# A change to a kernel

A Trainium2 kernel in raw Bass. Each change is traced through the code before it is run; then its result is given, and at the end why.

## The inputs

From the reference program:

~~~python
D_MODEL = 1024
BATCH = 1
SEQ = 512
DEPTH = 1
HEAD_DIM = 64
A_HEADS = 8
A_KV = 2
A_GROUP = A_HEADS // A_KV
A_WINDOW = 128
B_HEADS = 8
B_KV = 2
B_GROUP = B_HEADS // B_KV
CMP_LEN = 32
CMP_STRIDE = 16
CMP_HIDDEN = 256
SLC_LEN = 64
SLC_TOPK = 16
B_WINDOW = 512
Q_BLOCK = 128
REL_BUCKETS = 32
REL_MAX_EXACT = 16
REL_MAX_DIST = 128
PEER_HEADS = 8
PEER_KEYS = 128
PEER_EXPERTS = PEER_KEYS * PEER_KEYS
PEER_QDIM = 256
PEER_HALF = PEER_QDIM // 2
PEER_TOPK = 16
PEER_CHUNK = 128
PLE_DIM = 256
EPS = 1e-6
A_QW = A_HEADS * HEAD_DIM
A_KVW = A_KV * HEAD_DIM
B_QW = B_HEADS * HEAD_DIM
B_KVW = B_KV * HEAD_DIM
IN_SPLIT_SIZES = (A_QW, A_KVW, A_KVW, B_QW, B_KVW, B_KVW, B_KVW, B_KVW, B_KVW, B_KVW, 3 * B_HEADS, 2 * D_MODEL)
IN_COLS = sum(IN_SPLIT_SIZES)
kernel_name = "hybrid_swa_nsa_peer_block"
_drawn_inputs = setup_inputs
def setup_inputs(seed: int = 0) -> dict:
    key = jax.random.key(seed)
    ks = jax.random.split(key, 32)
    f32 = jnp.float32
    def nrm(k, shape, scale):
        return jax.random.normal(k, shape, f32) * scale
    L, D = DEPTH, D_MODEL
    return {
        'x': nrm(ks[0], (BATCH, SEQ, D), 1.0),
        'p': nrm(ks[1], (DEPTH, BATCH, SEQ, PLE_DIM), 1.0),
        'g_mix': 1.0 + nrm(ks[2], (L, D), 0.05),
        'w_in': nrm(ks[3], (L, D, IN_COLS), D ** -0.5),
        'a_sink': nrm(ks[4], (L, A_KV, A_GROUP), 0.5),
        'rel_bias': nrm(ks[5], (REL_BUCKETS, A_HEADS + B_HEADS), 0.5),
        'cmp_pos': nrm(ks[6], (L, CMP_LEN, HEAD_DIM), 0.1),
        'cmp_k_w1': nrm(ks[7], (L, CMP_LEN * HEAD_DIM, CMP_HIDDEN), (CMP_LEN * HEAD_DIM) ** -0.5),
        'cmp_k_w2': nrm(ks[8], (L, CMP_HIDDEN, HEAD_DIM), CMP_HIDDEN ** -0.5),
        'cmp_v_w1': nrm(ks[9], (L, CMP_LEN * HEAD_DIM, CMP_HIDDEN), (CMP_LEN * HEAD_DIM) ** -0.5),
        'cmp_v_w2': nrm(ks[10], (L, CMP_HIDDEN, HEAD_DIM), CMP_HIDDEN ** -0.5),
        'w_up_a': nrm(ks[11], (L, A_QW, D), A_QW ** -0.5),
        'w_up_b': nrm(ks[12], (L, B_QW, D), B_QW ** -0.5),
        'w_o': nrm(ks[13], (L, D, D), D ** -0.5),
        'g_ffn': 1.0 + nrm(ks[14], (L, D), 0.05),
        'peer_wq': nrm(ks[15], (L, D, PEER_HEADS * PEER_QDIM), D ** -0.5),
        'peer_k1': nrm(ks[16], (L, PEER_KEYS, PEER_HALF), PEER_HALF ** -0.5),
        'peer_k2': nrm(ks[17], (L, PEER_KEYS, PEER_HALF), PEER_HALF ** -0.5),
        'peer_u': nrm(ks[18], (L, PEER_EXPERTS, D), D ** -0.5),
        'peer_v': nrm(ks[19], (L, PEER_EXPERTS, D), 0.5),
        'g_ple': 1.0 + nrm(ks[20], (L, D), 0.05),
        'w_ple_gate': nrm(ks[21], (L, D, D), D ** -0.5),
        'w_ple': nrm(ks[22], (L, PLE_DIM, D), PLE_DIM ** -0.5),
        'g_final': 1.0 + nrm(ks[23], (D,), 0.05),
    }
def setup_inputs(seed=0):
    import zlib
    import numpy as np
    out = dict(_drawn_inputs(seed))
    spreads = {}
    factors = {'a_sink': 6.374, 'g_ple': 6.548}
    for name, (base, spread) in spreads.items():
        noise = np.random.default_rng([zlib.crc32(name.encode()), seed]).standard_normal(out[name].shape)
        drawn = base * np.exp(spread * noise) if base else spread * noise
        out[name] = __import__('jax').numpy.asarray(drawn.astype(out[name].dtype))
    for name, factor in factors.items():
        out[name] = (out[name] * factor).astype(out[name].dtype)
    return out
~~~

## The kernel

This version passes the check below. Parts that the changes do not touch are left out, as marked.

~~~python
import math
from contextlib import ExitStack
import numpy as np
import concourse.bass as bass
from concourse import mybir
D = 1024
S = 512
P = 128
TILES = S // P
KC = D // P
HALF = 512
DH = 64
HEADS = 8
# ... lines 14 to 17 left out
NCMP = S // CMP_STRIDE - CMP_LEN // CMP_STRIDE + 1
LPAIR = CMP_LEN // 2
PK = 128
PH = 8
TK = 16
# ... lines 23 to 27 left out
RUNS = [(0, 1, 16), (1, 1, 8), (2, 1, 5), (3, 1, 4), (4, 1, 3), (5, 3, 2), (8, 8, 1)]
NCAND = sum(na * nb for _, na, nb in RUNS)
LOW_RUNS = [(0, 1, 0, 8), (1, 1, 0, 4), (2, 2, 0, 2), (4, 4, 0, 1)]
HIGH_RUNS = [(0, 1, 8, 16), (1, 1, 4, 8), (2, 1, 2, 5), (3, 1, 2, 4), (4, 1, 1, 3), (5, 3, 1, 2), (8, 8, 0, 1)]
NLOW = sum(na * (b1 - b0) for _, na, b0, b1 in LOW_RUNS)
ROW_LEN = [nb for _, na, nb in RUNS for _ in range(na)]
ROW_START = [sum(ROW_LEN[:r]) for r in range(TK)]
PICK_ORDER = [h * TK + k for h0, h1, k0 in ((0, 4, 0), (4, 8, 0), (0, 8, 8)) for h in range(h0, h1)
              for k in range(k0, k0 + 8)]
# ... lines 37 to 48 left out
NBLK = B_WQ1 + 2 * PH
NPACK = B_UP1 + 2 * PH
RING = 5
SLOTS = 8
NG = 2
DT = (TILES - NG) * P
CHUNKS = PK
SRING = 4
WGRP = 4
WG = DT // WGRP
FIRST_MIX = 62
TURN_AT = 59
# ... lines 61 to 66 stand in the diff
    width = S + P
    out = np.zeros((BUCKETS + 1, width), np.float32)
    for y in range(width):
        dist = y - (P - 1)
        if dist < 0:
            out[BUCKETS, y] = 1.0
            continue
        b = dist
        if dist >= MAX_EXACT:
            b = MAX_EXACT + int(math.log(dist / MAX_EXACT) / math.log(MAX_DIST / MAX_EXACT) * (BUCKETS - MAX_EXACT))
            b = min(b, BUCKETS - 1)
        out[b, y] = 1.0
    return out
def build(nc, a, out):
    f32, i32, u32 = mybir.dt.float32, mybir.dt.int32, mybir.dt.uint32
    ALU, ACT, AX = mybir.AluOpType, mybir.ActivationFunctionType, mybir.AxisListType
    V, T, A, G = nc.vector, nc.tensor, nc.scalar, nc.gpsimd
    ctx = ExitStack()
    with ctx:
        def sb(name, shape, dt=f32):
            return ctx.enter_context(nc.sbuf_tensor(name, shape, dt))
        def sem(name):
            return ctx.enter_context(nc.semaphore(name))
# ... lines 90 to 97 left out
        eidx = sb("eidx", [P, NG * COLS], i32)
        gate = sb("gate", [P, NG * COLS])
        stat = sb("stat", [P, 64])
        dots = sb("dots", [P, NG, COLS])
        wts = sb("wts", [P, NG, COLS])
        relb = sb("relb", [BUCKETS + 1, 2 * HEADS])
        epsc = sb("epsc", [P, 1])
        candno = sb("candno", [P, NCAND])
# ... lines 106 to 108 left out
        def place(start, shape, dt=None):
            n = int(np.prod(shape))
            assert start + n <= ARENA, (start, shape)
# ... lines 112 to 114 left out
            if len(shape) == 2:
                v = v.rearrange("p (a b) -> p a b", a=shape[0])
            if len(shape) == 3:
                v = v.rearrange("p (a b c) -> p a b c", a=shape[0], b=shape[1])
# ... lines 119 to 128 left out
        slots = [place(SL + i * D, [D])[0] for i in range(SLOTS - 2)] + [xs[:, t, :] for t in range(NG, TILES)]
        assert SL + (SLOTS - 2) * D <= XS
        mix_rows = sum(STEP_ROWS[s % len(STEP_ROWS)] for s in range(WG + 1))
        early_sums = EARLY_DOTS + mix_rows - NG * COLS
        low_slots = NG * COLS + -(-early_sums // SLOTS) * SLOTS
        vslots = slots[:SLOTS - 2] + [place(H2 + i * D, [D])[0] for i in range(2)]
        def row_slot(n):
            return (slots if n < low_slots else vslots)[n % SLOTS]
# ... lines 137 to 162 left out
        s12_0, _ = place(2048, [2 * PH, PK])
        s12_1, _ = place(4096, [2 * PH, PK])
# ... lines 165 to 170 left out
        for t in range(2, TILES):
            v, ra = place(ra, [2 * PH, PK])
            s12.append(v)
        assert ra == 64 * DT + KC * S
        hn = [None] * TILES
        for t in (2, 3, 0):
            hn[t], ra = place(ra, [D])
        scr = hn[0]
        vals, idxu = [None] * 2, [None] * 2
        for par in range(2):
            vals[par], ra = place(ra, [2 * PH, TK])
            idxu[par], ra = place(ra, [2 * PH, TK], u32)
        idxf, ra = place(ra, [2 * PH, TK])
        cand, ra = place(ra, [PH, NCAND])
        crest, ra = place(ra, [PH, NCAND])
        cidx, ra = place(ra, [PH, NCAND])
        assert ra <= 112 * DT
        hn[1], _ = place(120 * DT, [D])
# ... lines 189 to 191 left out
        posu, ra = place(ra, [PH, TK], u32)
        posf, ra = place(ra, [PH, TK])
        esel, ra = place(ra, [PH, TK])
# ... lines 195 to 204 left out
        assert ha == XS + NG * D
# ... lines 206 to 216 left out
        psum = ctx.enter_context(nc.psum_tensor("psum", [P, 8, HALF], f32))
        ps = [psum[:, i, :] for i in range(8)]
        dot_rows = [psum[:, 2 * t:2 * t + 2, :].rearrange("p a b -> p (a b)") for t in range(NG)]
# ... lines 220 to 227 left out
        rdram = nc.dram_tensor("bias_rows", (2 * HEADS, S + P), f32, kind="Internal").ap()
# ... lines 229 to 237 left out
        rows_normed = sem("rows_normed")
        rows_turned = sem("rows_turned")
# ... lines 240 to 263 left out
        turned_out_act = sem("turned_out_act")
        turned_out_dve = sem("turned_out_dve")
        values_added = sem("values_added")
        heads_out = sem("heads_out")
        gate_made = sem("gate_made")
        gate_out = sem("gate_out")
        gate_sig = sem("gate_sig")
        up_made = sem("up_made")
        merged = sem("merged")
        wo_ready = sem("wo_ready")
        wo_added = sem("wo_added")
        query_ready = sem("query_ready")
# ... lines 276 to 281 stand in the diff
        row_gathered = [sem(f"row_gathered{b}") for b in range(SLOTS)]
        row_used = sem("row_used")
        rows_stashed = sem("rows_stashed")
        rows_back = sem("rows_back")
        stream_loaded = [sem(f"stream_loaded{i}") for i in range(SRING)]
        split_ready = sem("split_ready")
        dense_gates_ready = sem("dense_gates_ready")
        picks_turned = sem("picks_turned")
        picks_out = sem("picks_out")
        dense_scores = sem("dense_scores")
        dense_gelu = sem("dense_gelu")
        hot1_ready = sem("hot1_ready")
# ... lines 294 to 303 left out
        dot_rows_ready = sem("dot_rows_ready")
# ... lines 305 to 326 left out
        for n_, rh_, br_ in BATCH:
            PAIRS.append(PAIRS[-1] + len(key_tiles(n_, br_)))
# ... lines 329 to 350 left out
            if b < B_WQ1:
                return (wo_block_used, KC + b - B_WO1) if b < B_WQ1 - 1 else (wo_ready, 8)
            return query_ready, PH + (b - B_WQ1) // 2 + 1
        def packed(b):
            if b < B_UP1:
                return b
            if b < B_WQ0:
                return B_UP0 + b - B_UP1
            if b < B_WO1:
                return B_UP1 + b - B_WQ0
            if b < B_WQ1:
# ... lines 362 to 367 stand in the diff
        FIRST_TAIL = 80
        ORDER = (0, 2, 3, 1)
        TURN_BANK = (2, 6, 2, 6)
        EMBED = (0, 4, 0, 4)
        block = ctx.enter_context(nc.Block())
        @block.sync
        def _(sp):
            for t in range(TILES):
                sp.dma_start(xs[:, t, :], a["x"][t * P:(t + 1) * P, :]).then_inc(x_loaded[t], 16)
            sp.dma_start(small[:, :], a["small"]).then_inc(consts_loaded, 16)
            sp.dma_start(relb[0:BUCKETS, :], a["rel_bias"]).then_inc(rel_loaded, 16)
            sp.dma_start(hot[:, :], a["hot"]).then_inc(rel_loaded, 16)
            for b in range(NBLK):
# ... lines 381 to 383 left out
                if b == RING - 1:
# ... lines 385 to 387 left out
                    for h in range(2 * HEADS):
                        w = 2 * P if h < HEADS else S
                        dst = biasA[:, h, :] if h < HEADS else biasB[:, h - HEADS, :]
                        src = bass.AP(tensor=rdram.tensor, offset=h * (S + P), ap=[[1, P], [1, w]])
                        sp.dma_start(dst, src).then_inc(bias_tiles_loaded, 16)
# ... lines 393 to 399 left out
            for i in range(2 * CHUNKS):
# ... lines 401 to 404 left out
                src = a["ut"][i, :, :] if i < CHUNKS else a["vd"][i - CHUNKS, :, :]
                sp.dma_start(stream[:, i % SRING, :], src).then_inc(stream_loaded[i % SRING], 16)
                if i == CHUNKS + SRING - 1:
                    sp.wait_ge(mix_made, WG)
                    for t in range(NG):
                        sp.dma_start(xs[:, t, :], xdram[t, :, :]).then_inc(rows_back, 16)
                if i == CHUNKS + FIRST_TAIL:
                    sp.wait_ge(row_used, low_slots)
                    for t in range(NG, TILES):
                        sp.dma_start(xs[:, t, :], xdram[t, :, :]).then_inc(rows_back, 16)
                piece, off = divmod(i - CHUNKS - TAIL_W, 4)
                if off == 0 and 0 <= piece < KC:
                    sp.wait_ge(values_made, 4 * piece + 4)
                    sp.dma_start(wpg[:, piece, :], a["w_pg"][:, piece, :]).then_inc(consts_loaded, 16)
                if off == 0 and KC <= piece < KC + 2:
# ... lines 420 to 432 left out
        def _(pool):
            G.memset(epsc[:, :], EPS).then_inc(pool_consts_set, 1)
            G.iota(iota[:, :], pattern=[[1, P]], base=0, channel_multiplier=0,
                   allow_small_or_imprecise_dtypes=True).then_inc(pool_consts_set, 1)
            G.memset(ident[:, :], 0.0).then_inc(pool_consts_set, 1)
            G.memset(cmask, 0.0).then_inc(pool_consts_set, 1)
            pool.wait_ge(pool_consts_set, 4)
            G.affine_select(out=ident[:, :], in_=ident[:, :], compare_op=ALU.not_equal, fill=1.0, base=0,
                            pattern=[[-1, P]], channel_multiplier=1).then_inc(pool_consts_set, 1)
            G.affine_select(out=cmask, in_=cmask, compare_op=ALU.is_ge, fill=NEG, base=-(CMP_LEN - 1),
                            pattern=[[P, TILES], [-CMP_STRIDE, NCMP]], channel_multiplier=1).then_inc(pool_consts_set, 1)
            for i, (n, rh, br) in enumerate(BATCH):
                w = NCMP if br == CMP else P * len(key_tiles(n, br))
                pool.wait_ge(scale_ready, i + 1)
                for r in range(REP):
                    last = G.tensor_scalar(sw[:, i % 3, r, 0:w], sw[:, i % 3, r, 0:w],
                                           scl[:, i, r:r + 1], None, ALU.mult)
                last.then_inc(probs_ready, 1)
            def gather(n):
                values, k = divmod(n, NG * COLS)
                col = k // COLS * COLS + PICK_ORDER[k % COLS]
                if n == 0:
                    pool.wait_ge(merged, 2 * KC)
                    pool.wait_ge(experts_known, 1)
                if n == 4 * 8:
                    pool.wait_ge(experts_known, 3)
                if n == COLS:
                    pool.wait_ge(experts_known, 4)
                if n == SLOTS - 2:
                    pool.wait_ge(rows_stashed, 16 * TILES)
                    pool.wait_ge(rows_normed, 2 * TILES)
                if n >= SLOTS:
                    pool.wait_ge(row_used, n - SLOTS + 1)
                if low_slots <= n < low_slots + SLOTS and n % SLOTS >= SLOTS - 2:
                    pool.wait_ge(dense_scores, CHUNKS)
# ... lines 468 to 475 stand in the diff
            def after(ins):
                nac[0] += 1
                ins.then_inc(act_step, 1)
                act.wait_ge(act_step, nac[0])
            act.wait_ge(pool_consts_set, 1)
            def norm_rows(t, col, sq):
                after(A.activation(sq[t], xs[:, t, :], ACT.Square, accum_out=stat[:, col + t:col + t + 1]))
            def first_root(t):
                A.activation(stat[:, 4 + t:5 + t], stat[:, t:t + 1], ACT.Sqrt, scale=1.0 / D,
                             bias=epsc[:, :]).then_inc(rms_ready, 1)
            A.activation(stat[:, 63:64], epsc[:, :], ACT.Sqrt)
# ... lines 487 to 496 left out
            for k in range(KC):
                act.wait_ge(rows_turned, k + 1)
                A.activation(hT[:, k, :], ps[k][:, :], ACT.Copy, scale=gmix[:, k:k + 1]).then_inc(hT_ready, 1)
            for j in range(11):
                act.wait_ge(proj_ready, j + 1)
                q = j < 4 or 5 <= j < 9
                A.activation(qk[:, j, :], ps[j % 8], ACT.Copy, scale=SCALE if q else 1.0).then_inc(proj_out, 1)
            for t in range(TILES):
                act.wait_ge(proj_ready, ZT + t + 1)
                A.activation(vn[:, t, :], ps[(ZT + t) % 8][:, 0:NAT_COLS], ACT.Copy).then_inc(proj_out, 1)
            act.wait_ge(proj_out, 11 + TILES)
            for t in range(TILES):
                last = A.activation(gsig[:, t, :], vn[:, t, 384:408], ACT.Sigmoid)
            last.then_inc(proj_out, 1)
            for kv in range(2):
                act.wait_ge(cmp_hidden_ready, kv + 1)
                for hb in range(2):
                    last = A.activation(gT[:, kv, hb, :], hidden(kv, hb), ACT.Gelu_apprx_tanh)
                last.then_inc(cmp_gelu_ready, 1)
            def pt_evac(i):
                n, rh, br = BATCH[i]
                rowsn = NCMP if br == CMP else P
                for q in range(PAIRS[i], PAIRS[i + 1]):
                    if q % 2 == 0:
# ... lines 521 to 523 left out
                        A.activation(pts[0:rowsn, q % 4, :], ps[5 + q % 2][0:rowsn, :], ACT.Copy).then_inc(turned_out_act, 1)
            for i in range(len(BATCH) + 2):
                if i >= 2:
                    pt_evac(i - 2)
                if i < len(BATCH):
# ... lines 529 to 531 left out
                    if br == SWA:
                        A.activation(esk[:, i, :], esk[:, i, :], ACT.Exp)
                    for r in range(REP):
                        last = A.activation(sw[:, i % 3, r, 0:w], sw[:, i % 3, r, 0:w], ACT.Exp,
                                            bias=nm[:, i, r:r + 1], accum_out=den[:, i, r:r + 1])
                    last.then_inc(exp_ready, 1)
                    if i % 2:
                        m, j = divmod(i // 2, 2)
                        act.wait_ge(gate_made, i // 2 + 1)
                        A.activation(gz[:, :, m, j * HT:(j + 1) * HT], ps[4].rearrange("p (h n) -> p h n", h=2),
                                     ACT.Copy).then_inc(gate_out, 1)
            act.wait_ge(gate_out, 2 * KC)
            for h in range(2):
                for m in range(0, KC, 2):
                    A.activation(gz[:, h, m:m + 2, :], gz[:, h, m:m + 2, :], ACT.Sigmoid).then_inc(gate_sig, 1)
            def peer_norm(t0, t1):
                for t in range(t0, t1):
                    act.wait_ge(wo_added, 2 * t + 2)
                    norm_rows(t, 8, hn)
                    A.activation(stat[:, 12 + t:13 + t], stat[:, 8 + t:9 + t], ACT.Sqrt, scale=1.0 / D,
                                 bias=epsc[:, :]).then_inc(rms_ready, 1)
            def turned_evac(h2T, h):
                for b in range(4):
                    act.wait_ge(rows_turned, KC + 4 * h + b + 1)
                    A.activation(h2T[:, 2 * b:2 * b + 2, :], ps[4 * h + b].rearrange("p (a b) -> p a b", a=2),
                                 ACT.Copy).then_inc(hT_ready, 1)
            def query_evac(h, p):
                act.wait_ge(query_ready, PH * h + p + 1)
                A.activation(qT[:, 2 * p:2 * p + 2, :], ps[4 + p % 2].rearrange("p (a b) -> p a b", a=2),
                             ACT.Copy).then_inc(query_out, 1)
            def score_evac(h, p):
                act.wait_ge(keyscores_ready, PH * h + p + 1)
                for t in range(2):
                    A.activation(s12[2 * h + t][:, 2 * p:2 * p + 2, :],
                                 ps[6 + p % 2][:, t * 2 * PK:(t + 1) * 2 * PK].rearrange("p (a b) -> p a b", a=2),
                                 ACT.Copy).then_inc(keyscores_out, 1)
# ... lines 568 to 573 left out
            def gate_exp(t):
                act.wait_ge(gate_args_ready, t + 1)
                A.activation(gdif[:, t, :], gdif[:, t, :], ACT.Exp).then_inc(gate_exps_ready, 1)
            def tail_norm(o):
                t = ORDER[o]
                act.wait_ge(sum_out, o + 1)
                A.activation(tjunk, xs[:, t, :], ACT.Square, accum_out=stat[:, 16 + t:17 + t]).then_inc(tail_rms, 1)
                act.wait_ge(tail_rms, 2 * o + 1)
                A.activation(stat[:, 32 + t:33 + t], stat[:, 16 + t:17 + t], ACT.Sqrt, scale=1.0 / D, bias=epsc[:, :]).then_inc(tail_rms, 1)
            def tail_gate(o):
                t = ORDER[o]
                act.wait_ge(tail_rrms, o + 1)
                for c in range(2):
                    act.wait_ge(tail_gate_made, 2 * o + c + 1)
                    A.activation(tsig[:, o % 2, c * HALF:(c + 1) * HALF], ps[TURN_BANK[o] + c], ACT.Sigmoid,
                                 scale=stat[:, 36 + t:37 + t]).then_inc(tail_gate_ready, 1)
            def tail_last_norm(o):
                t = ORDER[o]
                act.wait_ge(tail_added, o + 1)
                A.activation(tjunk, xs[:, t, :], ACT.Square, accum_out=stat[:, 20 + t:21 + t]).then_inc(final_rms, 1)
                act.wait_ge(final_rms, 2 * o + 1)
                A.activation(stat[:, 40 + t:41 + t], stat[:, 20 + t:21 + t], ACT.Sqrt, scale=1.0 / D, bias=epsc[:, :]).then_inc(final_rms, 1)
            peer_norm(0, 2)
# ... lines 597 to 602 stand in the diff
            gate_exp(1)
            def gelu_dots(t):
                act.wait_ge(row_used, COLS * (t + 1))
                A.activation(dots[:, t, :], dots[:, t, :], ACT.Gelu_apprx_tanh).then_inc(gelu_ready, 1)
            def dense_activate(c):
                late = WGRP * groups_before(c)
                sc = chunk_scores(c)
                act.wait_ge(dense_scores, c + 1)
                if late:
                    if c - LATE > FIRST_MIX:
                        act.wait_ge(late_applied, c - LATE - FIRST_MIX)
                    last = A.activation(late_gelu[:, c % LATE, 0:late], sc[:, 0:late], ACT.Gelu_apprx_tanh)
                if late < DT:
                    last = A.activation(mixed[:, c, late:DT], sc[:, late:DT], ACT.Gelu_apprx_tanh)
                last.then_inc(dense_gelu, 1)
            def copy_mix(g):
                c0 = first_copied(g)
                act.wait_ge(mix_made, g + 1)
                A.activation(mixed[:, c0:CHUNKS, WGRP * g:WGRP * (g + 1)],
                             mix_bank(g).rearrange("p (j c) -> p c j", j=WGRP)[:, c0:CHUNKS, :],
                             ACT.Copy).then_inc(mix_copied, 1)
            def part_hots(g):
                if g >= 2:
                    act.wait_ge(mix_made, g - 1)
                for j in range(WGRP):
                    tok = WGRP * g + j
                    last = A.activation(hot2[:, g % 2, j, :], iota[:, :], ACT.Abs, scale=-1.0,
                                        bias=pickT[:, 1, tok:tok + 1])
                last.then_inc(hot2_apart, 1)
            def gate_hots(g):
                act.wait_ge(hot2_apart, g + 1)
                for j in range(WGRP):
                    tok = WGRP * g + j
                    last = A.activation(hot2[:, g % 2, j, :], hot2[:, g % 2, j, :], ACT.Relu,
                                        scale=pickT[:, 3, tok:tok + 1], bias=pickT[:, 2, tok:tok + 1])
                last.then_inc(hot2_gated, 1)
            for c in range(CHUNKS):
                if c == 8:
                    act.wait_ge(experts_known, 3)
                if c == TURN_AT:
                    act.wait_ge(picks_turned, 2)
                    A.activation(pickT[:, 0:2, :], ps[4].rearrange("p (a b) -> p a b", a=2), ACT.Copy).then_inc(picks_out, 1)
                    A.activation(pickT[:, 2, :], ps[5][:, 0:DT], ACT.Copy).then_inc(picks_out, 1)
                    A.activation(pickT[:, 3, :], ps[5][:, 0:DT], ACT.Copy, scale=-1.0).then_inc(picks_out, 1)
# ... lines 647 to 678 left out
        def _(dve):
            ndv = [0]
            def after(ins):
                ndv[0] += 1
                ins.then_inc(dve_step, 1)
                dve.wait_ge(dve_step, ndv[0])
            V.memset(relb[BUCKETS:BUCKETS + 1, :], NEG).then_inc(mask_row_set, 1)
            def first_square(t):
                dve.wait_ge(x_loaded[t], 16)
                V.tensor_tensor_reduce(out=early[:, t, :], in0=xs[:, t, :], in1=xs[:, t, :], scale=1.0, scalar=0.0,
                                       op0=ALU.mult, op1=ALU.add, accum_out=stat[:, t:t + 1]).then_inc(squares_ready, 1)
            def first_norm(t):
                dve.wait_ge(rms_ready, t + 1)
                after(V.reciprocal(stat[:, 24 + t:25 + t], stat[:, 4 + t:5 + t]))
                V.tensor_scalar(early[:, t, :], xs[:, t, :], stat[:, 24 + t:25 + t], None, ALU.mult).then_inc(rows_normed, 1)
# ... lines 694 to 700 left out
            after(V.tensor_copy(rbias[0:2 * HEADS, HALF:S + P], ps[7][0:2 * HEADS, 0:P]))
            V.memset(rbias[0:HEADS, 2 * P - 1:S + P], NEG).then_inc(bias_rows_out, 1)
            dve.wait_ge(pool_consts_set, 6)
            off = 0
            for a0, na, b0, b1 in LOW_RUNS + HIGH_RUNS:
                for x in range(na):
                    start = ROW_START[a0 + x]
                    V.tensor_copy(candno[:, off:off + b1 - b0], iota[:, start + b0:start + b1])
                    off += b1 - b0
            for kv in range(2):
                j = 11 + kv
                dve.wait_ge(proj_ready, j + 1)
                for g in range(GROUPS):
                    src = ps[j % 8][g * DH:(g + 1) * DH, :]
                    for par in range(2):
                        v = bass.AP(tensor=src.tensor, offset=src.offset + par,
                                    ap=[list(src.ap[0]), [2, LPAIR], [CMP_STRIDE, NCMP]])
                        pos = posT[g * DH:(g + 1) * DH, par:CMP_LEN:2].unsqueeze(2).broadcast_to([DH, LPAIR, NCMP])
                        V.tensor_tensor(cm[par * DH:(par + 1) * DH, kv, :, g * NCMP:(g + 1) * NCMP], v, pos,
                                        ALU.add).then_inc(windows_ready, 1)
# ... lines 721 to 730 left out
            def scores(i):
# ... lines 732 to 734 left out
                if br == CMP:
                    dve.wait_ge(scores_ready, 4 * i + 4)
                    src = psum[:, 0:2, 0:2 * NCMP].rearrange("p g (r c) -> p g r c", r=2)
                    mask = cmask[:, n, :].unsqueeze(1).unsqueeze(1).broadcast_to([P, 2, 2, NCMP])
                    dst = sw[:, i % 3, :, 0:NCMP].rearrange("p (g r) c -> p g r c", g=2)
                    V.tensor_tensor(dst, src, mask, ALU.add).then_inc(scores_biased, 4)
                    dve.wait_ge(scores_biased, 4 * i + 4)
                    after(V.tensor_reduce(mx[:, i, :], sw[:, i % 3, :, 0:NCMP], AX.X, ALU.max))
                    V.tensor_scalar(nm[:, i, :], mx[:, i, :], NEG / 10, -1.0, ALU.max, ALU.mult).then_inc(max_ready, 1)
                    return
                w = P * len(key_tiles(n, br))
                for j in range(4):
# ... lines 747 to 751 left out
                    V.tensor_tensor_reduce(out=sw[:, i % 3, u, 0:w], in0=ps[j][:, 0:w], in1=bias,
                                           scale=1.0, scalar=sink[:, h:h + 1] if br == SWA else NEG,
                                           op0=ALU.add, op1=ALU.max, accum_out=mx[:, i, u:u + 1]).then_inc(scores_biased, 1)
                dve.wait_ge(scores_biased, 4 * i + 4)
                ins = V.tensor_scalar(nm[:, i, :], mx[:, i, :], -1.0, None, ALU.mult)
                if br == SWA:
                    after(ins)
                    ins = V.tensor_tensor(by_group(esk[:, i, :]), heads_of(sink, rh), by_group(nm[:, i, :]), ALU.add)
                ins.then_inc(max_ready, 1)
            def row_scales(i):
                n, rh, br = BATCH[i]
                dve.wait_ge(exp_ready, i + 1)
                if br == SWA:
                    after(V.tensor_tensor(den[:, i, :], den[:, i, :], esk[:, i, :], ALU.add))
                after(V.tensor_scalar(den[:, i, :], den[:, i, :], 1e-30, None, ALU.max))
# ... lines 767 to 769 left out
                after(V.reciprocal(rcp[:, i, :], den[:, i, :]))
                k = {CMP: 0, SLC: 1, WIN: 2}[br]
                V.tensor_tensor(by_group(scl[:, i, :]), by_group(rcp[:, i, :]),
                                heads_of(gsig[:, n, k * HEADS:(k + 1) * HEADS], rh), ALU.mult).then_inc(scale_ready, 1)
# ... lines 774 to 804 left out
            def merge(h, m):
# ... lines 806 to 808 left out
                after(V.tensor_tensor(gz[:, h, m, :], gz[:, h, m, :], ps[4 + m % 4], ALU.mult))
                V.tensor_tensor(mT[:, m, h * HT:(h + 1) * HT], gz[:, h, m, 0:HT], gz[:, h, m, HT:2 * HT],
                                ALU.add).then_inc(merged, 1)
            def add_mixer(t):
                for c in range(2):
                    dve.wait_ge(wo_ready, 2 * t + c + 1)
                    V.tensor_tensor(xs[:, t, c * HALF:(c + 1) * HALF], xs[:, t, c * HALF:(c + 1) * HALF],
                                    ps[2 * (t % 2) + c][:, :], ALU.add).then_inc(wo_added, 1)
            def peer_norm(t0, t1):
                for t in range(t0, t1):
                    dve.wait_ge(rms_ready, TILES + t + 1)
                    after(V.reciprocal(stat[:, 28 + t:29 + t], stat[:, 12 + t:13 + t]))
                    V.scalar_tensor_tensor(hn[t], xs[:, t, :], stat[:, 28 + t:29 + t], gffn,
                                           ALU.mult, ALU.mult).then_inc(rows_normed, 1)
# ... lines 823 to 833 left out
            def top_of_halves(h, p):
                dve.wait_ge(keyscores_out, 2 * (PH * h + p) + 2)
                rest = scratch(2 * h).rearrange("p (j n) -> p j n", n=PK)
                rows = [(vals[t], idxu[t], s12[2 * h + t], 2 * p + x, 2 * t + x) for t in range(2) for x in range(2)]
                for v, i, sc, j, r in rows:
                    last = V.max(v[:, j, 0:8], sc[:, j, :])
                after(last)
                for v, i, sc, j, r in rows:
                    V.max_index(i[:, j, 0:8], v[:, j, 0:8], sc[:, j, :])
                    last = V.match_replace(rest[:, r, :], v[:, j, 0:8], sc[:, j, :], -3e38)
                after(last)
                for v, i, sc, j, r in rows:
                    last = V.max(v[:, j, 8:16], rest[:, r, :])
# ... lines 847 to 860 stand in the diff
                        d = dst[:, :, off:off + na * nb].rearrange("p h (x y) -> p h x y", x=na)
                        last = V.tensor_tensor(d, src[:, :, 0, a0:a0 + na].unsqueeze(3).broadcast_to([P, PH, na, nb]),
                                               src[:, :, 1, b0:b1].unsqueeze(2).broadcast_to([P, PH, na, nb]), ALU.add)
                        off += na * nb
                after(last)
            def top_pairs(t):
                for h in range(PH):
                    last = V.max(tops[:, h, 0:8], cand[:, h, :])
                after(last)
                for h in range(PH):
                    V.max_index(posu[:, h, 0:8], tops[:, h, 0:8], cand[:, h, :])
                    last = V.match_replace(crest[:, h, :], tops[:, h, 0:8], cand[:, h, :], -3e38)
                after(last)
                for h in range(PH):
                    last = V.max(tops[:, h, 8:16], crest[:, h, :])
                after(last)
                for h in range(PH):
                    V.max_index(posu[:, h, 8:16], tops[:, h, 8:16], crest[:, h, :])
# ... lines 879 to 885 stand in the diff
                shape = [P, nh, 8, n]
                after(V.tensor_tensor(eq, candno[:, 0:n].unsqueeze(1).unsqueeze(1).broadcast_to(shape),
# ... lines 888 to 893 stand in the diff
                number_experts(t, 2 * pair, 2 * pair + 2, 8, NCAND)
            def publish(t, h0, h1, k0, k1):
                V.tensor_copy(eidx[:, t * COLS:(t + 1) * COLS].rearrange("p (h k) -> p h k", h=PH)[:, h0:h1, k0:k1],
                              esel[:, h0:h1, k0:k1]).then_inc(experts_known, 1)
            def split(t):
                e = esel.rearrange("p h k -> p (h k)")
                i1, i2 = first[:, t - NG, :], second[:, t - NG, :]
                after(V.tensor_scalar(i1, e, 1.0 / PK, -(PK - 1) / (2 * PK), ALU.mult, ALU.add))
                after(V.tensor_scalar(i1, i1, 12582912.0, -12582912.0, ALU.add, ALU.add))
                V.scalar_tensor_tensor(i2, i1, -float(PK), e, ALU.mult, ALU.add).then_inc(split_ready, 1)
                dve.wait_ge(split_ready, t - NG + 1)
            def gates(t):
                gd = gdif[:, t, :].rearrange("p (h k) -> p h k", h=PH)
                to = gate[:, t * COLS:(t + 1) * COLS] if t < NG else gateD[:, t - NG, :]
                dve.wait_ge(gate_exps_ready, t + 1)
                after(V.tensor_reduce(gsum, gd, AX.X, ALU.add))
                after(V.reciprocal(grec, gsum))
                last = V.tensor_tensor(to.rearrange("p (h k) -> p h k", h=PH), gd,
                                       grec.unsqueeze(2).broadcast_to([P, PH, TK]), ALU.mult)
                if t < NG:
                    after(last)
# ... lines 915 to 920 left out
            def tail_turned(o):
                for c in range(2):
                    dve.wait_ge(tail_turned_pe, 2 * o + c + 1)
                    V.tensor_tensor(tT[:, o % 2, 4 * c:4 * c + 4, :], ps[TURN_BANK[o] + c].rearrange("p (a b) -> p a b", a=4),
                                    gple[:, 4 * c:4 * c + 4].unsqueeze(2).broadcast_to([P, 4, P]), ALU.mult).then_inc(tail_lhs_ready, 1)
            def tail_add(o):
                t = ORDER[o]
                dve.wait_ge(tail_embed_made, o + 1)
                for c in range(2):
                    dve.wait_ge(tail_gate_ready, 2 * o + c + 1)
                    last = V.tensor_tensor(tsig[:, o % 2, c * HALF:(c + 1) * HALF], tsig[:, o % 2, c * HALF:(c + 1) * HALF],
                                           ps[EMBED[o] + c], ALU.mult)
                after(last)
                V.tensor_tensor(xs[:, t, :], xs[:, t, :], tsig[:, o % 2, :], ALU.add).then_inc(tail_added, 1)
            def tail_out(o):
                t = ORDER[o]
                dve.wait_ge(final_rms, 2 * o + 2)
                after(V.reciprocal(stat[:, 44 + t:45 + t], stat[:, 40 + t:41 + t]))
                V.scalar_tensor_tensor(xs[:, t, :], xs[:, t, :], stat[:, 44 + t:45 + t], gfin,
                                       ALU.mult, ALU.mult).then_inc(tile_done, 1)
            def add_dense(t):
                if t == NG:
# ... lines 943 to 946 left out
                for c in range(2):
                    b = VALUE_BANK[t - NG] + c
                    last = V.tensor_tensor(xs[:, t, c * HALF:(c + 1) * HALF], xs[:, t, c * HALF:(c + 1) * HALF], ps[b],
                                           ALU.add)
# ... lines 951 to 955 left out
            number_low(0, 0)
# ... lines 957 to 960 left out
            number_low(0, 1)
            for pair in range(4):
                number_high(0, pair)
            publish(0, 4, 8, 0, 8)
            publish(0, 0, 8, 8, 16)
            def dot(t, k):
                n = t * COLS + k
                col = PICK_ORDER[k]
                dve.wait_ge(row_gathered[n % SLOTS], 16 * (n // SLOTS + 1))
                V.tensor_tensor_reduce(out=row_slot(n), in0=dot_rows[t], in1=row_slot(n),
                                       scale=1.0, scalar=0.0, op0=ALU.mult, op1=ALU.add,
                                       accum_out=dots[:, t, col:col + 1]).then_inc(row_used, 1)
            def weigh(t):
                dve.wait_ge(gelu_ready, t + 1)
                V.tensor_tensor(wts[:, t, :], dots[:, t, :], gate[:, t * COLS:(t + 1) * COLS],
                                ALU.mult).then_inc(weights_ready, 1)
                dve.wait_ge(weights_ready, t + 1)
            early_sum = psum[:, 0:2, :].rearrange("p a b -> p (a b)")
            def sum_early(k):
                n = NG * COLS + k
                w = wts[:, 0, PICK_ORDER[k]:PICK_ORDER[k] + 1]
                dve.wait_ge(row_gathered[n % SLOTS], 16 * (n // SLOTS + 1))
                dve.wait_ge(row_used, n)
                if k == 0:
                    V.tensor_scalar(early_sum, row_slot(n), w, None, ALU.mult).then_inc(row_used, 1)
                    return
                V.scalar_tensor_tensor(early_sum, row_slot(n), w, early_sum, ALU.mult, ALU.add).then_inc(row_used, 1)
            def accumulate(t, k):
                n = (NG + t) * COLS + k
                w = wts[:, t, PICK_ORDER[k]:PICK_ORDER[k] + 1]
                k0 = 0 if t else early_sums
                row = row_slot(n)
                dve.wait_ge(row_gathered[n % SLOTS], 16 * (n // SLOTS + 1))
                if k == k0 + 1:
                    V.tensor_scalar(odd, row, w, None, ALU.mult).then_inc(row_used, 1)
                    return
                to = odd if (k - k0) % 2 else xs[:, t, :] if t else early_sum
                dve.wait_ge(row_used, n if k == k0 else n - 1)
                V.scalar_tensor_tensor(to, row, w, to, ALU.mult, ALU.add).then_inc(row_used, 1)
            def close(t):
                dve.wait_ge(row_used, (NG + t + 1) * COLS)
                if t == 0:
                    dve.wait_ge(rows_back, 16 * NG)
                    after(V.tensor_tensor(xs[:, t, :], xs[:, t, :], early_sum, ALU.add))
                V.tensor_tensor(xs[:, t, :], xs[:, t, :], odd, ALU.add).then_inc(sum_out, 1)
            def apply_mix(g):
# ... lines 1007 to 1010 left out
                V.tensor_tensor(at, at, mix_bank(g).rearrange("p (j c) -> p c j", j=WGRP)[:, 0:c0, :],
                                ALU.mult).then_inc(mix_applied, 1)
            def apply_late(c):
                late = WGRP * groups_before(c)
                if late == 0:
                    return
                dve.wait_ge(dense_gelu, c + 1)
                dve.wait_ge(mix_copied, groups_before(c))
                V.tensor_tensor(mixed[:, c, 0:late], mixed[:, c, 0:late], late_gelu[:, c % LATE, 0:late],
                                ALU.mult).then_inc(late_applied, 1)
            def later_top(t, step):
                if step == 0:
# ... lines 1023 to 1037 stand in the diff
                        split(t)
            def make_hots(g):
                if g >= 2:
                    dve.wait_ge(mix_made, g - 1)
# ... lines 1042 to 1049 stand in the diff
                step, off = divmod((k - 2) * TOP_UNITS, 108)
                if off >= TOP_UNITS:
                    step = -1
                if 0 <= step < 5:
                    later_top(1, step)
                if 5 <= step < 13:
                    top_of_halves(1, step - 5)
                if 13 <= step < 18:
                    later_top(2, step - 13)
                if 18 <= step < 23:
                    later_top(3, step - 18)
                if k == 40:
                    gates(0)
# ... lines 1063 to 1066 left out
            def take_row(n):
                if n < NG * COLS:
                    dot(*divmod(n, COLS))
                    return
                if n == NG * COLS:
                    weigh(0)
                sum_early(n - NG * COLS)
# ... lines 1074 to 1126 left out
        def _(pe):
# ... lines 1128 to 1132 left out
            for t in range(TILES):
                pe.wait_ge(rows_normed, t + 1)
                for k in range(KC):
                    last = T.transpose(ps[k][:, t * P:(t + 1) * P], early[:, t, k * P:(k + 1) * P], ident[:, :])
                    if t == TILES - 1:
                        last.then_inc(rows_turned, 1)
# ... lines 1139 to 1287 left out
            def project_out(h):
                b0 = B_WO1 if h else B_WO0
                pe.wait_ge(merged, KC * (h + 1))
                for k in range(KC):
                    arrive(b0 + k)
                    for t in range(2):
                        for c in range(2):
                            last = T.matmul(ps[2 * t + c], mT[:, k, (2 * h + t) * P:(2 * h + t + 1) * P],
                                            blk(b0 + k)[:, c * HALF:(c + 1) * HALF], start=(k == 0), stop=(k == KC - 1))
# ... lines 1297 to 1300 left out
            def turn(h):
                for t in range(2):
                    pe.wait_ge(rows_normed, TILES + 2 * h + t + 1)
                    for b in range(4):
                        for kk in range(2):
                            k = 2 * b + kk
                            last = T.transpose(ps[4 * h + b][:, (2 * kk + t) * P:(2 * kk + t + 1) * P],
                                               hn[2 * h + t][:, k * P:(k + 1) * P], ident[:, :])
                        if t:
                            last.then_inc(rows_turned, 1)
            def scores(h, p):
# ... lines 1312 to 1314 left out
                for t in range(2):
                    for jj in range(2):
                        last = T.matmul(ps[6 + p % 2][:, (2 * t + jj) * PK:(2 * t + jj + 1) * PK],
# ... lines 1318 to 1382 left out
            def turn_picks():
                pe.wait_ge(split_ready, 2)
# ... lines 1385 to 1449 left out
def lay_out(i):
# ... lines 1451 to 1479 left out
    small = np.concatenate([
        f["g_mix"][0].reshape(KC, P).T, f["g_ple"][0].reshape(KC, P).T, np.concatenate([pos, pos]),
        np.broadcast_to(f["a_sink"][0].reshape(1, HEADS), (P, HEADS)),
# ... lines 1483 to 1485 left out
    return {
# ... lines 1487 to 1491 left out
        "g_ffn": np.broadcast_to(f["g_ffn"][0][None], (P, D)),
        "g_final": np.broadcast_to(f["g_final"][None], (P, D)),
# ... lines 1494 to 1498 left out
        "ut": f["peer_u"][0].reshape(PK, PK, KC, P).transpose(1, 3, 2, 0).reshape(PK, P, D),
        "vd": f["peer_v"][0].reshape(PK, PK, D).transpose(1, 0, 2),
    }
def kernel(**inputs):
# ... lines 1503 to 1506 left out
    for name, v in lay_out(inputs).items():
        v = np.ascontiguousarray(v)
        arrays[f"in_{name}"] = v
        aps[name] = nc.dram_tensor(f"in_{name}", v.shape, mybir.dt.from_np(v.dtype), kind="ExternalInput").ap()
# ... lines 1511 to 1514 left out
~~~

## The check

Each version is built for the chip and then run in the instruction-level simulator with its race detector on. The run must end, and the outputs must be finite and agree with the reference within bounds. A version can fail by a data race, a semaphore race, a deadlock, NaN or inf, wrong values, a read of memory that it has not written, or a refusal by the build. The simulator fills memory that was never written with NaN and refuses most reads of bytes that still belong to an earlier tile. The race detector takes semaphore waits and drains, with what follows from them, as order. Queue order serves between TensorE's matmuls and transposes, except in the row-tile case below; on another engine it does not order a compute instruction's write after an earlier compute instruction's read, whatever the distance. It also counts as data races, when nothing orders them, two engines on one PSUM bank and 32-partition quadrant, reads included; two matmuls from different row tiles of one tiling mode into one bank and quadrant; and two Pool instructions in which different Q7 cores both read or both write the same 16 partitions, the cores being counted from each operand's start partition. A wait on an engine's compute instruction covers its earlier compute instructions. Most reads of SBUF or PSUM bytes last written under another tensor's name are refused, padding included.

## Change 1, to the kernel above

~~~diff
--- before.py
+++ after.py
@@ -61,6 +61,10 @@
 EARLY_DOTS = 120
 STEP_ROWS = (2, 2, 3)
 TOP_UNITS = 23
+TOP_STEPS = 5
+FIRST_STEP = {1: 0, 2: 13, 3: 18}
+DOT_OF_STEP = [-(-108 * s // TOP_UNITS) + 2 for s in range(TOP_UNITS)]
+CHAINS = 6
 LATE = 4
 HT = 2 * P
 def bucket_onehot():
@@ -276,6 +280,12 @@
         query_out = sem("query_out")
         keyscores_ready = sem("keyscores_ready")
         keyscores_out = sem("keyscores_out")
+        halves_known = sem("halves_known")
+        numbers_step = sem("numbers_step")
+        numbers_made = sem("numbers_made")
+        positions_known = sem("positions_known")
+        matches_made = sem("matches_made")
+        matches_used = sem("matches_used")
         gate_args_ready = sem("gate_args_ready")
         gate_exps_ready = sem("gate_exps_ready")
         experts_known = sem("experts_known")
@@ -362,6 +372,15 @@
                 return B_WO0 + b - B_WO1
             return B_UP1 + b - B_WQ1
         VALUE_BANK = (6, 4)
+        def chain(c):
+            if c < 2:
+                return 4 * c, 4 * c + 4, 0, NLOW
+            return 2 * c - 4, 2 * c - 2, 8, NCAND
+        match_rooms = (hn[0], hn[2], hn[3])
+        def matches(t, c):
+            h0, h1, k0, n = chain(c)
+            room = match_rooms[(CHAINS * (t - 1) + c) % 3]
+            return room[:, 0:(h1 - h0) * 8 * n].rearrange("p (h k c) -> p h k c", h=h1 - h0, k=8)
         def hidden(kv, hb):
             return ps[((1, 2), (7, 5))[kv][hb]][:, 0:GROUPS * NCMP]
         TAIL_W = 20
@@ -468,8 +487,51 @@
                 G.indirect_dma_start(out=row_slot(n), out_offset=None, in_=a["v"] if values else a["u"],
                                      in_offset=bass.IndirectOffsetOnAxis(ap=eidx[:, col:col + 1], axis=0)
                                      ).then_inc(row_gathered[n % SLOTS], 16)
+            def number_pairs(t):
+                steps = 2 * (t - 1)
+                if t == 1:
+                    pool.wait_ge(experts_known, 3)
+                if t == 2:
+                    pool.wait_ge(experts_known, 4)
+                    pool.wait_ge(halves_known, 1)
+                if t == 3:
+                    pool.wait_ge(split_ready, 1)
+                G.tensor_copy(idxf, idxu[t % 2]).then_inc(numbers_step, 1)
+                pool.wait_ge(numbers_step, steps + 1)
+                i4 = idxf.rearrange("p (h s) k -> p h s k", s=2)
+                G.tensor_scalar(i4[:, :, 0, :], i4[:, :, 0, :], float(PK), None, ALU.mult).then_inc(numbers_step, 1)
+                pool.wait_ge(numbers_step, steps + 2)
+                off = 0
+                for a0, na, b0, b1 in LOW_RUNS + HIGH_RUNS:
+                    nb = b1 - b0
+                    d = cidx[:, :, off:off + na * nb].rearrange("p h (x y) -> p h x y", x=na)
+                    last = G.tensor_tensor(d, i4[:, :, 0, a0:a0 + na].unsqueeze(3).broadcast_to([P, PH, na, nb]),
+                                           i4[:, :, 1, b0:b1].unsqueeze(2).broadcast_to([P, PH, na, nb]), ALU.add)
+                    off += na * nb
+                last.then_inc(numbers_made, 1)
+            def match(t, c):
+                h0, h1, k0, n = chain(c)
+                made = CHAINS * (t - 1) + c
+                shape = [P, h1 - h0, 8, n]
+                pool.wait_ge(positions_known, t)
+                if made >= 3:
+                    pool.wait_ge(matches_used, made - 2)
+                G.tensor_tensor(matches(t, c), candno[:, 0:n].unsqueeze(1).unsqueeze(1).broadcast_to(shape),
+                                posf[:, h0:h1, k0:k0 + 8].unsqueeze(3).broadcast_to(shape),
+                                ALU.is_equal).then_inc(matches_made, 1)
             for n in range(2 * NG * COLS):
                 gather(n)
+                for t in range(1, TILES):
+                    step = FIRST_STEP[t]
+                    after_pairs, after_low, after_high = [DOT_OF_STEP[step + x] + SLOTS for x in (1, 2, 3)]
+                    if n == (SLOTS - 1 if t == 1 else DOT_OF_STEP[step - 1] + SLOTS):
+                        number_pairs(t)
+                    if after_pairs <= n < after_pairs + 3:
+                        match(t, n - after_pairs)
+                    if after_low <= n < after_low + 2:
+                        match(t, 3 + n - after_low)
+                    if n == after_high:
+                        match(t, 5)
         @block.scalar
         def _(act):
             nac = [0]
@@ -597,6 +659,9 @@
             turned_evac(h2T0, 0)
             heads_evac(0)
             peer_norm(2, 4)
+            for t in range(NG):
+                act.wait_ge(rows_normed, TILES + NG)
+                A.activation(dot_rows[t], hn[t], ACT.Copy).then_inc(dot_rows_ready, 1)
             turned_evac(h2T1, 1)
             heads_evac(1)
             gate_exp(0)
@@ -847,14 +912,21 @@
                 after(last)
                 for v, i, sc, j, r in rows:
                     last = V.max_index(i[:, j, 8:16], v[:, j, 8:16], rest[:, r, :])
-                after(last)
+                if h and p == PH - 1:
+                    last.then_inc(halves_known, 1)
+                    dve.wait_ge(halves_known, 1)
+                else:
+                    after(last)
             def pair_up(t):
-                after(V.tensor_copy(idxf, idxu[t % 2]))
-                i4 = idxf.rearrange("p (h s) k -> p h s k", s=2)
                 v4 = vals[t % 2].rearrange("p (h s) k -> p h s k", s=2)
-                after(V.tensor_scalar(i4[:, :, 0, :], i4[:, :, 0, :], float(PK), None, ALU.mult))
                 whole = [(a0, na, 0, nb) for a0, na, nb in RUNS]
-                for src, dst, runs in ((v4, cand, whole), (i4, cidx, LOW_RUNS + HIGH_RUNS)):
+                sums = [(v4, cand, whole)]
+                if t == 0:
+                    after(V.tensor_copy(idxf, idxu[0]))
+                    i4 = idxf.rearrange("p (h s) k -> p h s k", s=2)
+                    after(V.tensor_scalar(i4[:, :, 0, :], i4[:, :, 0, :], float(PK), None, ALU.mult))
+                    sums.append((i4, cidx, LOW_RUNS + HIGH_RUNS))
+                for src, dst, runs in sums:
                     off = 0
                     for a0, na, b0, b1 in runs:
                         nb = b1 - b0
@@ -879,7 +951,11 @@
                 V.tensor_tensor(gdif[:, t, :].rearrange("p (h k) -> p h k", h=PH), tops,
                                 tops[:, :, 0:1].broadcast_to([P, PH, TK]), ALU.subtract).then_inc(gate_args_ready, 1)
                 dve.wait_ge(gate_args_ready, t + 1)
-                after(V.tensor_copy(posf, posu))
+                if t == 0:
+                    after(V.tensor_copy(posf, posu))
+                    return
+                V.tensor_copy(posf, posu).then_inc(positions_known, 1)
+                dve.wait_ge(positions_known, t)
             def number_experts(t, h0, h1, k0, n):
                 nh = h1 - h0
                 eq = scratch(t)[:, 0:nh * 8 * n].rearrange("p (h k c) -> p h k c", h=nh, k=8)
@@ -888,6 +964,15 @@
                                       posf[:, h0:h1, k0:k0 + 8].unsqueeze(3).broadcast_to(shape), ALU.is_equal))
                 after(V.tensor_tensor(eq, eq, cidx[:, h0:h1, 0:n].unsqueeze(2).broadcast_to(shape), ALU.mult))
                 after(V.tensor_reduce(esel[:, h0:h1, k0:k0 + 8], eq, AX.X, ALU.add))
+            def number_matched(t, c):
+                h0, h1, k0, n = chain(c)
+                eq = matches(t, c)
+                shape = [P, h1 - h0, 8, n]
+                dve.wait_ge(numbers_made, t)
+                dve.wait_ge(matches_made, CHAINS * (t - 1) + c + 1)
+                after(V.tensor_tensor(eq, eq, cidx[:, h0:h1, 0:n].unsqueeze(2).broadcast_to(shape), ALU.mult))
+                V.tensor_reduce(esel[:, h0:h1, k0:k0 + 8], eq, AX.X, ALU.add).then_inc(matches_used, 1)
+                dve.wait_ge(matches_used, CHAINS * (t - 1) + c + 1)
             def number_low(t, half):
                 number_experts(t, 4 * half, 4 * half + 4, 0, NLOW)
             def number_high(t, pair):
@@ -1023,15 +1108,10 @@
                     pair_up(t)
                 if step == 1:
                     top_pairs(t)
-                if step == 2:
-                    number_low(t, 0)
-                    number_low(t, 1)
-                if step == 3:
-                    number_high(t, 0)
-                    number_high(t, 1)
+                if step >= 2:
+                    number_matched(t, 2 * step - 4)
+                    number_matched(t, 2 * step - 3)
                 if step == 4:
-                    number_high(t, 2)
-                    number_high(t, 3)
                     if t < NG:
                         publish(t, 0, PH, 0, TK)
                     else:
@@ -1042,8 +1122,6 @@
                 V.tensor_tensor(hot1[:, g % 2, :, :], iota[:, :].unsqueeze(1).broadcast_to([P, WGRP, P]),
                                 pickT[:, 0, WGRP * g:WGRP * (g + 1)].unsqueeze(2).broadcast_to([P, WGRP, P]),
                                 ALU.is_equal).then_inc(hot1_ready, 1)
-            for t in range(NG):
-                V.tensor_copy(dot_rows[t], hn[t]).then_inc(dot_rows_ready, 1)
             dve.wait_ge(dot_rows_ready, NG)
             for k in range(EARLY_DOTS):
                 dot(0, k)
~~~

### Trace

1. Hunks in order.
   - Constants `FIRST_STEP`, `DOT_OF_STEP`, `CHAINS` (`TOP_STEPS` has no printed use).
   - Six semaphores: `halves_known`, `numbers_step`, `numbers_made`, `positions_known`, `matches_made`, `matches_used`.
   - `chain` and `matches`: rooms `hn[0]`, `hn[2]`, `hn[3]`, cycled by index.
   - Pool gains `number_pairs` (`idxf`, `cidx`) and `match` (the rooms), interleaved with gathers.
   - ACT now fills `dot_rows` (banks 0-3).
   - `top_of_halves` ends with `halves_known` for h=1, p=7.
   - `pair_up` builds `cidx` only for t=0.
   - `top_pairs` posts `positions_known` for t≥1.
   - `number_matched` replaces the low/high calls in `later_top`.
   - The DVE copies into `dot_rows` go; no wait goes with them.

2. Shapes. NLOW = 8+4+4+4 = 20 and NCAND = 16+8+5+4+3+6+8 = 50. A low chain needs 4·8·20 = 640 words and a high chain 2·8·50 = 800, within D = 1024. Chains 2..5 give heads 0-2, 2-4, 4-6, 6-8 at k0=8, the split of `number_high`. The Pool's `cidx` runs follow `LOW_RUNS + HIGH_RUNS`, the order of `candno`, so values agree.

3. Operand legality. Pool operands are all SBUF and start at partition 0, so each core stays on its own 16 partitions. Patterns have three free dims, as the DVE ones had. The Trainium skill's page on GPSIMD lists copies and two-input elementwise work; it does not say whether `is_equal` runs there. No printed rule refuses it, so a small doubt stays. The ACT copy writes fp32 to PSUM, which is allowed.

4. Does ACT's earlier copy collide in banks 0-3? ACT has passed `act.wait_ge(wo_added, 2 * t + 2)` with t=3, value 8, so every DVE read in `add_mixer` and the matmuls before it are done. The `packed` order puts WQ0 before WO1, so `turn(0)` precedes `project_out(1)`, and ACT's own reads of those banks are ordered through that chain, given the PE's own wait in lines left out. `turn(1)` uses `ps[4 * h + b]`, banks 4-7; queries use 4-5 and key scores 6-7. The source is covered by `rows_normed` ≥ 6. DVE still has `dve.wait_ge(dot_rows_ready, NG)` before its first dot.

5. Could DVE scratch overwrite `hn[0]` before ACT reads it? The body of `scratch` is left out. The former DVE copy read `hn[0]` after all tile-0 numbering, so scratch for tile 0 cannot be `hn[0]`; later tiles' scratch follows `dot_rows_ready`. Banks 0-3 as tile-0 scratch would have met `project_out(1)`, which makes that implausible too.

6. Step positions. `DOT_OF_STEP` gives s=0..5: 2, 7, 12, 17, 21, 26; s=12: 59; 13..17: 64, 68, 73, 78, 82; 18..22: 87, 92, 96, 101, 106. The DVE test agrees: k=7 gives 115 = 108+7, step 1; k=59 gives 1311 = 12·108+15, step 12.

7. Deadlock for t=1? `number_pairs(1)` follows gather 7 and waits `experts_known` 3, published before any dot (one publish is in omitted lines; the passing wait at n=32 needs the same 3). Matches 0,1,2 follow gathers 15,16,17; gather 15 needs `row_used` 8, which dot 7 supplies, and step 1 then posts `positions_known` 1. Step 2, k=12, needs matches 0 and 1; gather 16 needs only `row_used` 9. Match 3 after gather 20 (`row_used` 13) waits `matches_used` 1 from step 2. Match 4 waits 2. Match 5 after gather 25 (`row_used` 18) waits `matches_used` 3, from step 3 at k=17. Step 4 at k=21 finds chains 4 and 5. No cycle.

8. Later tiles. t=2: pairs at n=67 (`row_used` 60, then `halves_known` after dot 59); matches at 76-78, 81-82, 86. Match 9 at 81 waits `matches_used` 7, from step 15. t=3: pairs at 90 (`row_used` 83; `split_ready` 1 comes at k=82); matches at 100-102, 104-105, 109. Step 22 at k=106 needs match 5: gather 109 needs `row_used` 102, and `matches_used` 15 comes from step 21. It ends.

9. Reuse of `idxf`, `idxu`, `cidx`. `number_pairs(1)` overwrites tile 0's `cidx` only after publish 3. `number_pairs(2)` waits `experts_known` 4, posted after DVE finished tile 1. `number_pairs(3)` waits `split_ready` 1. `top_of_halves(1, ...)` rewrites `idxu` only after DVE waited `numbers_made` 1, which covers the Pool's earlier read. `numbers_step` waits are 1,2 / 3,4 / 5,6, matching two increments per tile.

10. Reuse of rooms and `posf`. Match m waits `matches_used` m−2, meaning match m−3 in the same room was reduced. If `top_of_halves(1)` scratches in `hn[0]`, it runs after match 3 is used and before `positions_known` 2, which match 6 waits for. `posf` is rewritten only after DVE waited for all six `matches_made`.

11. Are `hn[2]` and `hn[3]` free when match 1 writes at n=16? `turn(1)` on PE reads them. DVE's wait on `dot_rows_ready` does not cover that, since ACT issues the copies before `turned_evac(h2T1, 1)`, and `gates(0)` comes only at k=40. Another path: gather 6 waits `rows_stashed` 64. The stash issue is in lines left out; SP's weight loop, with RING 5, has its last loads held by `query_ready` up to 8+5+1 = 14, which follows `turn(1)`. A stash issued after that loop closes the question. Its place is not printed, so this stays the weakest link.

12. Do dense writes hit the rooms? `hn[2]` begins at 64·256+4096 = 20480 = 80·DT, so the rooms are `mixed` chunks 80-91. ACT stops at c=59 for `picks_turned` 2, which needs `split_ready` 2, after the last `number_matched`. That closes it.

13. Weighing. Slots, counts and values agree, and no cycle appears. The riskiest new access is the Pool write of `hn[2]` and `hn[3]` against `turn(1)`; `pool.wait_ge(rows_stashed, 16 * TILES)` most likely closes it through SP's waits. If it does not, the first failure would be a data race. The forecast is a pass.

Verdict before the run: it passes the check (chance of passing: 77 in 100).

### Result

The version was refused by the build.

~~~text
AssertionError: tensor_tensor on nc.gpsimd: is_equal with in0 dt.float32, in1 dt.float32 and out dt.float32 has no Pool-engine datapath: with a floating-point out the Pool engine runs only pow, or add, subtract and mult on floating-point inputs (neuron-cc: NCC_IBIR766 "the Pool engine only supports pow/add/subtract/mult for float TensorTensor", or NCC_IXCG966 / NCC_IXCG083 when in0 is a 32- or 64-bit integer); use nc.vector.tensor_tensor
  line 1590, in kernel: build(nc, aps, out)
  line 451, in build: @block.gpsimd
  line 530, in _: match(t, n - after_pairs)
  line 519, in match: G.tensor_tensor(matches(t, c), candno[:, 0:n].unsqueeze(1).unsqueeze(1).broadcast_to(shape),
~~~

## Trying a fix

Step 3 left this doubt open: whether `is_equal` runs on the Pool. The message settles it. For fp32 `in0`, `in1` and `out`, a Pool `tensor_tensor` may only be pow, add, subtract or mult. `match` is the one place that breaks this; `number_pairs` uses add. A repair needs a Pool subtract and a DVE compare fused into the existing multiply.

~~~diff
--- before.py
+++ after.py
@@ -519,5 +519,5 @@
                 G.tensor_tensor(matches(t, c), candno[:, 0:n].unsqueeze(1).unsqueeze(1).broadcast_to(shape),
                                 posf[:, h0:h1, k0:k0 + 8].unsqueeze(3).broadcast_to(shape),
-                                ALU.is_equal).then_inc(matches_made, 1)
+                                ALU.subtract).then_inc(matches_made, 1)
             for n in range(2 * NG * COLS):
                 gather(n)
@@ -968,8 +968,11 @@
                 h0, h1, k0, n = chain(c)
                 eq = matches(t, c)
-                shape = [P, h1 - h0, 8, n]
                 dve.wait_ge(numbers_made, t)
                 dve.wait_ge(matches_made, CHAINS * (t - 1) + c + 1)
-                after(V.tensor_tensor(eq, eq, cidx[:, h0:h1, 0:n].unsqueeze(2).broadcast_to(shape), ALU.mult))
+                for h in range(h0, h1):
+                    e = eq[:, h - h0, :, :]
+                    last = V.scalar_tensor_tensor(e, e, 0.0, cidx[:, h, 0:n].unsqueeze(1).broadcast_to([P, 8, n]),
+                                                  ALU.is_equal, ALU.mult)
+                after(last)
                 V.tensor_reduce(esel[:, h0:h1, k0:k0 + 8], eq, AX.X, ALU.add).then_inc(matches_used, 1)
                 dve.wait_ge(matches_used, CHAINS * (t - 1) + c + 1)
~~~

The Pool now writes `candno - posf`, exact for these small integers and zero only at the match. DVE turns zero into one and multiplies by `cidx`, head by head, so each pattern has two free dims. Heads touch disjoint parts of the room, and `after(last)` covers them before the reduce. Semaphore counts stay. The remaining risks are the build's view of the fused compare and the unprinted order of `turn(1)` before the Pool writes `hn[2]` and `hn[3]`. Chance of passing: 80 in 100.

The patched version failed with a data race.

~~~text
RaceCondition: Single-core race (core 0)
WRITE(arena) without proper synchronization with prior op READ(arena) which is PE instruction #1237, but this WRITE is only synchronized with PE instructions through #1236.
Prior Instruction I-10048 :  PE Matmult wait:S[rows_normed]>=7 out=[dt.float32@psum_set+2048:[[4096, 128], [1, 128]]] in=[dt.float32@ident_set:[[128, 128], [1, 128]], dt.float32@arena_set+20480:[[50176, 128], [1, 128]]] start_tensor_calc=True stop_tensor_calc=True is_transpose=True tile_size=(128, 128) tile_position=(0, 0) 
Current Instruction I-1097 :  PL TensorTensor wait:S[positions_known]>=1 out=[dt.float32@arena_set+20480:[[50176, 128], [1, 640]]] in=[dt.float32@candno_set:[[50, 128], [0, 4], [0, 8], [1, 20]], dt.float32@arena_set+29232:[[50176, 128], [16, 4], [1, 8], [0, 20]]] op=AluOpType.subtract  update:S[matches_made]++1
~~~

### A second try, on top of the first

The first try's cause was right: the Pool `TensorTensor` now builds as a subtract, and a race it hid shows. It is the link that step 11 called weakest. The write at `arena` 20480, 640 words wide, is `match(1, 1)` in `match_rooms[1]`, which is `hn[2]`. The prior read is PE #1237, waiting for `rows_normed` 7, that is TILES+2·1+0+1: the first transpose of tile 2 in `turn(1)`. The Pool is ordered only through #1236, so `rows_stashed` did not close it. `dot_rows_ready` comes from ACT before `turned_evac(h2T1, 1)`. The next chain has the same gap on `hn[3]`. A repair has to order both rooms after `turn(1)`. Its last increment brings `rows_turned` to KC+8 = 16, or 2·KC, after all its transposes. One Pool wait at `made == 1` supplies that, while chain 0 in `hn[0]` needs none.

~~~diff
--- before.py
+++ after.py
@@ -515,4 +515,6 @@
                 shape = [P, h1 - h0, 8, n]
                 pool.wait_ge(positions_known, t)
+                if made == 1:
+                    pool.wait_ge(rows_turned, 2 * KC)
                 if made >= 3:
                     pool.wait_ge(matches_used, made - 2)
~~~

The count 16 is reached only by the last transposes of `turn(1)`, and PE completes in order, so reads of `hn[2]` and `hn[3]` precede every later room write. `turn(1)` needs `rows_normed` 8, given before the dots, and likely no gather past 16, so no cycle is expected. No increment is added. What remains is a further hidden conflict in later tiles or at unprinted lines, or wrong values from the fused compare; both look less likely than a pass. Chance of passing: 80 in 100.

The patched version passed the check.

The run confirms that the Pool subtract, the per-head DVE compare and the wait for 16 pass together; the patched version was not run on a chip, and no run tested the wait without the other hunks. The first try's "A repair needs a Pool subtract" is too strong: leaving the comparison on DVE also meets the rule. The patch cures both faults but gives up the Pool's comparison. That the wait closes no cycle rested partly on left-out lines.

## Why change 1 failed

For the build, the operation decides: with a floating-point output the Pool's `tensor_tensor` runs only pow, or add, subtract and mult on floating-point inputs. The rule comes from the message. Before the change the comparison stood in `number_experts` on `V`.

The second fault has its rule in the check's text: only waits and drains, with what follows from them, order one engine's write after another's read. Before the change `match`, whose write raced, did not exist.

On a chip. The build refuses this version, so no program exists and nothing reaches a chip.

The trace in hindsight. Step 3 went wrong: "No printed rule refuses it, so a small doubt stays." It asked whether `is_equal` runs on the Pool engine, found no rule, and took that absence as leave; partitions and free dims were checked, while the operation with its dtypes stayed unsettled. The printed code held a hint, though not a rule. `is_equal` in `tensor_tensor` stood only on `V`, and the Pool compares before the change were `affine_select`, a different instruction.

Step 11 found the right place and named it the weakest link, but step 13 then judged that `rows_stashed` "most likely closes it". The run of the first patch shows that it does not, and the patched version waits for `rows_turned` 16. The race already stood in the failing version's code, hidden by the refusal. The numbers recounted in steps 6 to 8 hold.

To carry over. When an elementwise instruction moves from the Vector engine to the Pool engine, check its operation together with its input and output dtypes, not only its memories and shapes. By the message, a `tensor_tensor` there with a floating-point output may be pow, or add, subtract or mult on floating-point inputs, and a comparison is refused. Then find, for each buffer that the Pool newly writes, the waits, direct or through other engines, that order the write after the earlier accesses on every other engine.
